# A change to a kernel

A Trainium2 kernel in raw Bass. Each change is traced through the code before it is run; then its result is given, and at the end why.

## The inputs

From the reference program:

~~~python
D_MODEL = 1024
BATCH = 1
SEQ = 256
DEPTH = 1
DEC_BATCH = 8
DEC_SEQ = 4
PAST_LEN = 2048
PAGE_SIZE = 128
D_RNN = D_MODEL
N_GATE_BLOCKS = 8
GATE_BLOCK = D_RNN // N_GATE_BLOCKS
CONV_A_WIDTH = 4
RG_C = 8.0
D_CONF = D_MODEL
CONF_WIDTH = 31
N_EXPERTS = 32
TOP_K = 4
D_EXPERT = D_MODEL
SWIGLU_LIMIT = 7.0
SWIGLU_ALPHA = 1.702
EPS = 1e-6
D_IN = D_RNN + 2 * D_CONF + 2 * D_MODEL
kernel_name = 'hawk_conformer_moe_parallel_step'
_drawn_inputs = setup_inputs
def setup_inputs(seed: int = 0) -> dict:
    key = jax.random.key(seed)
    ks = jax.random.split(key, 40)
    f32 = jnp.float32
    nrm = lambda k, shape, s: jax.random.normal(k, shape, f32) * s
    L = DEPTH
    lam_u = jax.random.uniform(ks[10], (L, D_RNN), f32, minval=0.9, maxval=0.999)
    lam_s = lam_u ** (1.0 / RG_C)
    return {
        'x_prompt': nrm(ks[0], (BATCH, SEQ, D_MODEL), 1.0),
        'x_sample': nrm(ks[1], (DEC_BATCH, DEC_SEQ, D_MODEL), 1.0),
        'state_conv_a': nrm(ks[2], (L, DEC_BATCH, CONV_A_WIDTH - 1, D_RNN), 1.0),
        'state_h': nrm(ks[3], (L, DEC_BATCH, D_RNN), 0.5),
        'state_conf': nrm(ks[4], (L, DEC_BATCH, CONF_WIDTH - 1, D_CONF), 0.5),
        'g_mix': 1.0 + nrm(ks[5], (L, D_MODEL), 0.02),
        'w_in': nrm(ks[6], (L, D_MODEL, D_IN), D_MODEL ** -0.5),
        'w_conv_a': nrm(ks[7], (L, CONV_A_WIDTH, D_RNN), CONV_A_WIDTH ** -0.5),
        'b_conv_a': nrm(ks[8], (L, D_RNN), 0.02),
        'w_rg_a': nrm(ks[9], (L, N_GATE_BLOCKS, GATE_BLOCK, GATE_BLOCK), GATE_BLOCK ** -0.5),
        'b_rg_a': nrm(ks[11], (L, D_RNN), 0.02),
        'w_rg_x': nrm(ks[12], (L, N_GATE_BLOCKS, GATE_BLOCK, GATE_BLOCK), GATE_BLOCK ** -0.5),
        'b_rg_x': nrm(ks[13], (L, D_RNN), 0.02),
        'rg_lambda': jnp.log(lam_s) - jnp.log1p(-lam_s),
        'w_conf_dw': nrm(ks[14], (L, CONF_WIDTH, D_CONF), CONF_WIDTH ** -0.5),
        'b_conf_dw': nrm(ks[15], (L, D_CONF), 0.02),
        'g_conf_ln': 1.0 + nrm(ks[16], (L, D_CONF), 0.02),
        'b_conf_ln': nrm(ks[17], (L, D_CONF), 0.02),
        'w_conf_pw': nrm(ks[18], (L, D_CONF, D_MODEL), D_CONF ** -0.5),
        'b_conf_pw': nrm(ks[19], (L, D_MODEL), 0.02),
        'w_out': nrm(ks[20], (L, D_MODEL, D_MODEL), D_MODEL ** -0.5),
        'g_ffn': 1.0 + nrm(ks[21], (L, D_MODEL), 0.02),
        'w_router': nrm(ks[22], (L, D_MODEL, N_EXPERTS), D_MODEL ** -0.5),
        'b_router': nrm(ks[23], (L, N_EXPERTS), 0.01),
        'w_gate': nrm(ks[24], (L, N_EXPERTS, D_MODEL, D_EXPERT), D_MODEL ** -0.5),
        'b_gate': nrm(ks[25], (L, N_EXPERTS, D_EXPERT), 0.02),
        'w_up': nrm(ks[26], (L, N_EXPERTS, D_MODEL, D_EXPERT), D_MODEL ** -0.5),
        'b_up': nrm(ks[27], (L, N_EXPERTS, D_EXPERT), 0.02),
        'w_down': nrm(ks[28], (L, N_EXPERTS, D_EXPERT, D_MODEL), D_EXPERT ** -0.5),
        'b_down': nrm(ks[29], (L, N_EXPERTS, D_MODEL), 0.02),
        'g_final': 1.0 + nrm(ks[30], (D_MODEL,), 0.02),
    }
def setup_inputs(seed=0):
    import zlib
    import numpy as np
    out = dict(_drawn_inputs(seed))
    spreads = {}
    factors = {'b_rg_a': 12.833,
     'b_conf_ln': 3.131,
     'b_router': 3.109,
     'b_gate': 6.605,
     'b_up': 8.0,
     'b_down': 6.285,
     'g_final': 21.28,
     'b_rg_x': 5.056}
    for name, (base, spread) in spreads.items():
        noise = np.random.default_rng([zlib.crc32(name.encode()), seed]).standard_normal(out[name].shape)
        drawn = base * np.exp(spread * noise) if base else spread * noise
        out[name] = __import__('jax').numpy.asarray(drawn.astype(out[name].dtype))
    for name, factor in factors.items():
        out[name] = (out[name] * factor).astype(out[name].dtype)
    return out
~~~

## The kernel

This version passes the check below. Parts that the changes do not touch are left out, as marked.

~~~python
from contextlib import ExitStack
import numpy as np
import concourse.bass as bass
from concourse import mybir
from concourse.alu_op_type import AluOpType as ALU
ACT = mybir.ActivationFunctionType
F32 = mybir.dt.float32
BF16 = mybir.dt.bfloat16
I32 = mybir.dt.int32
AX_X = mybir.AxisListType.X
P = 128
D = 1024
NT = D // P
T_P = 256
SEQS, STEPS = 8, 4
T_S = SEQS * STEPS
T = T_P + T_S
TILES = 3
T_PAD = TILES * P
KA, KC = 4, 31
HA, HC = KA - 1, KC - 1
E = 32
CAP = 64
# ... lines 24 to 26 left out
W_DW, W_CA, B_CA, B_RA, B_RX, LAM, B_DW, G_LN, B_LN, B_PW = 0, 31, 35, 36, 37, 38, 39, 40, 41, 42
# ... lines 28 to 32 left out
TILE_ORDER = (2, 0, 1)
BK_GU, BK_D, BK_X, BK_SEL, BK_HT, BK_OUT = 0, 2, 3, 4, 5, 6
# ... lines 35 to 56 left out
JOBS = mixer_jobs()
JOB = {name: j for j, (name, _) in enumerate(JOBS)}
def emptied_before(j, who):
    return sum(w == who for _, w in JOBS[:j + 1])
def build(nc, A, O):
    with ExitStack() as ctx:
        def sb(name, shape, dt=F32):
            return ctx.enter_context(nc.sbuf_tensor(name, shape, dt))
        def sem(name):
            return ctx.enter_context(nc.semaphore(name))
        ring = sb("ring", [P, SLOTS, SLOT])
        acc = sb("acc", [P, TILES, D])
        par = sb("par", [P, NT, N_PAR])
        w_rg = sb("w_rg", [P, 2, NT, P])
        w_rt = sb("w_rt", [P, NT, E])
        b_rt = sb("b_rt", [P, E])
        g_mix = sb("g_mix_c", [P, NT])
        g_ffn = sb("g_ffn_c", [P, NT])
# ... lines 75 to 80 stand in the diff
        stat = sb("stat", [P, 8 * TILES])
        lamw = sb("lamw", [P, 6, NT])
        lg = sb("lg", [P, TILES, E + 4])
        lgr = sb("lgr", [P, TILES, E + 4])
        top = sb("top", [P, TILES, 8])
        mask = sb("mask", [P, TILES, E])
        mask_h = sb("mask_h", [P, TILES, E], BF16)
        comb = sb("comb", [P, TILES, E])
        rank = sb("rank", [P, TILES, E])
        rnk2 = sb("rnk2", [P, TILES, E])
        counts = sb("counts", [P, E + 1], I32)
        cntf = sb("cntf", [P, E + 1])
        WS = 21504
        ws = sb("ws", [P, WS])
        at = [0]
        def take(words):
            at[0] += words
            assert at[0] <= WS, at
            return ws[:, at[0] - words:at[0]]
# ... lines 100 to 130 left out
        st_x = ig_w[:, 0:2 * D].rearrange("p (b d) -> p b d", b=2)
        v_new = ig_w[:, 2 * D:2 * D + NT * T_S].rearrange("p (c t) -> p c t", c=NT)
        xa_new = ga_w[:, TW + 2 * D:TW + 2 * D + NT * SEQS * HA].rearrange("p (c t) -> p c t", c=NT)
        silu = [vx_w[:, TW + c * T:TW + (c + 1) * T] for c in range(NT - 1)] + [sg_w[:, T:2 * T]]
        v_sum = xc_w[:, 2 * T_S * KC:2 * T_S * KC + T]
        v_sq = silu[0:NT - 1] + [sg_w[:, 0:T]]
        at[0] = 0
        h_tok = take(TILES * D).rearrange("p (i d) -> p i d", i=TILES)
        h_cm_w = take(NT * T_PAD)
        h_cm = h_cm_w.rearrange("p (k t) -> p k t", k=NT)
# ... lines 141 to 152 stand in the diff
        u_e = take(D)[0:CAP]
        hid = take(D)[0:CAP]
# ... lines 155 to 164 stand in the diff
        def bank(j):
            return ps[:, j % 8, :]
        s_x = [sem(f"x{i}_loaded") for i in range(TILES)]
        s_par = sem("params_loaded")
        s_sta = sem("conv_a_and_h_state_loaded")
# ... lines 170 to 177 stand in the diff
        s_wrg = sem("gate_blocks_loaded")
        landed = [sem(f"slot{s}_landed") for s in range(SLOTS)]
        used = sem("chunks_used")
        filled = sem("psum_filled")
# ... lines 182 to 184 left out
        s_const = sem("constants_ready")
        s_seed = sem("constant_seeds_ready")
# ... lines 187 to 211 left out
        s_m = sem("merged_ready")
        s_hn = sem("h_normed")
        s_split = sem("h_parts_cast")
        s_rest = sem("h_rest_ready")
# ... lines 216 to 221 left out
        s_pick = sem("gate_up_bias_picks_ready")
        s_pickd = sem("down_bias_picks_ready")
# ... lines 224 to 238 left out
        s_add = sem("output_added")
# ... lines 240 to 278 left out
        def more_pieces(eng, most, piece, before=None, after=None):
# ... lines 280 to 292 left out
        with nc.Block() as block:
            @block.sync
            def _(sp):
                for i in range(2):
                    sp.dma_start(acc[:, i, :], A["x_prompt"][0, i * P:(i + 1) * P, :]).then_inc(s_x[i], 16)
                sp.wait_ge(s_zero, 1)
                sp.dma_start(acc[0:T_S, 2, :], flat(A["x_sample"])).then_inc(s_x[2], 16)
                for n in range(MIX_CHUNKS):
                    if n == 1:
                        sp.dma_start(sta_rows[0:SEQS * HA, :], flat(A["state_conv_a"][0])).then_inc(s_sta, 16)
                        sp.dma_start(sta_rows[SEQS * HA:SEQS * KA, :], A["state_h"][0]).then_inc(s_sta, 16)
                        sp.dma_start(stc_rows[0:SEQS * HC // 2],
                                     flat(A["state_conf"][0]).rearrange("(h p) d -> p h d", h=2)).then_inc(s_stc, 16)
                        sp.wait_ge(s_par, 160)
                    if n == 4:
                        for m, name in enumerate(("w_rg_a", "w_rg_x")):
                            sp.dma_start(w_rg[:, m], A[name][0].rearrange("n c d -> c n d")).then_inc(s_wrg, 16)
                        sp.dma_start(w_rt[:], A["w_router"][0].rearrange("(p k) e -> p k e", k=NT)).then_inc(s_rt, 16)
                        sp.dma_start(b_rt[:], A["b_router"].to_broadcast([P, E])).then_inc(s_rt, 16)
                        sp.dma_start(g_ffn[:], A["g_ffn"][0].rearrange("(p k) -> p k", k=NT)).then_inc(s_rt, 16)
                    if n >= SLOTS:
                        sp.wait_ge(filled, JOB[LAST_FILL[n - SLOTS]] + 1)
                    for h in range(2):
                        if n < 10:
                            c = w_in_cols(n, h)
                            dst = slot_half(n, h).rearrange("p (k n) -> p k n", k=NT)
                            sp.dma_start(dst, w_in[:, :, c:c + 256]).then_inc(landed[n % SLOTS], 16)
                        elif n < 12:
                            k = 4 * (n - 10) + 2 * h
                            dst = slot_half(n, h).rearrange("p (k n) -> p k n", k=2)
                            sp.dma_start(dst, w_pw[:, k:k + 2, :]).then_inc(landed[n % SLOTS], 16)
                        else:
                            dst = slot_half(n, h).rearrange("p (k n) -> p k n", k=4)
                            cols = slice((n - 12) * 512, (n - 11) * 512)
                            sp.dma_start(dst, w_out[:, 4 * h:4 * h + 4, cols]).then_inc(landed[n % SLOTS], 16)
                def load(e, m, slot, kind, q):
                    if type(m) is int and m < SLOTS:
                        sp.wait_ge(filled, JOB[LAST_FILL[MIX_CHUNKS - SLOTS + m]] + 1)
                    else:
                        sp.wait_ge(used, m - SLOTS + 1)
                    for h in range(2):
# ... lines 334 to 338 left out
                        sp.dma_start(dst, src).then_inc(landed[slot], 16)
# ... lines 340 to 343 left out
                sp.wait_ge(filled, JOB["i7"] + 1)
                for k in range(2):
                    sp.dma_start(early_down[k], w_down[EARLY, :, k * D:(k + 1) * D]).then_inc(s_early, 16)
# ... lines 347 to 349 left out
                sp.wait_ge(filled, JOB["ho1"] + 1)
                sp.wait_ge(s_m, NT)
                for h in range(2):
# ... lines 353 to 360 stand in the diff
                load_early(3)
                sp.wait_ge(filled, JOB["logits1"] + 1)
                load_early(2)
                sp.wait_ge(s_split, 3 * TILES)
                for h in range(2):
                    sp.dma_start(spare[:, h * HALF:(h + 1) * HALF],
# ... lines 367 to 386 left out
                more_pieces(sp, most, load_piece, after=lambda: sp.wait_ge(s_fin, 2 * TILES))
                for i in range(TILES):
                    sp.wait_ge(s_fin, i + 1)
                    dst = O[0][0, i * P:(i + 1) * P, :] if i < 2 else flat(O[1])
                    sp.dma_start(dst, h_tok[0:min(P, T - i * P), i, :]).then_inc(s_end, 16)
                sp.wait_ge(s_end, 48)
            @block.gpsimd
            def _(pool):
                pool.memset(ident[:], 0.0).then_inc(s_seed, 1)
                pool.memset(tri[:], 1.0).then_inc(s_seed, 1)
                pool.memset(ones[:], 1.0 / D).then_inc(s_const, 1)
                pool.memset(ones_h[:], 1.0).then_inc(s_const, 1)
                pool.wait_ge(s_seed, 1)
                pool.affine_select(out=ident[:], in_=ident[:], compare_op=ALU.not_equal, fill=1.0, base=0,
                                   pattern=[[-1, P]], channel_multiplier=1).then_inc(s_const, 1)
                pool.wait_ge(s_seed, 2)
                pool.affine_select(out=tri[:], in_=tri[:], compare_op=ALU.is_gt, fill=0.0, base=0,
# ... lines 404 to 409 stand in the diff
                    pool.dma_start(par_rows[r:r + n, :], A[name][0] if n > 1 else A[name]).then_inc(s_par, 16)
                for c in range(0, NT, 2):
# ... lines 412 to 418 left out
                    if c == 0:
                        pool.wait_ge(empt_v, EV("par"))
                        pool.wait_ge(empt_a, EA("stc3"))
                        pool.wait_ge(filled, JOB["sta"] + 1)
                    else:
                        pool.wait_ge(s_conv, (c - 2) * (KC + 2) + CONV_MID)
                    for cc in (c, c + 1):
# ... lines 426 to 428 left out
                        for t in range(STEPS):
                            ins = pool.tensor_tensor(taps_s[:, cc % 2, :, t, :], v[:, :, t:t + KC], w, ALU.mult)
                        ins.then_inc(s_tap, 1)
                pool.dma_start(O[7][0][:, 0:HC - STEPS, :], A["state_conf"][0][:, STEPS:HC, :]).then_inc(s_store, 16)
# ... lines 433 to 447 left out
                for c in range(1, NT):
# ... lines 449 to 452 left out
                    pool.tensor_tensor(v_sum, vc[:, 0, :] if c == 1 else v_sum, vc[:, c, :], ALU.add).then_inc(s_vsum, 1)
                for c in range(1, NT):
                    pool.wait_ge(s_sqv, c + 1)
                    if c > 1:
                        pool.wait_ge(s_vsq, c - 1)
                    pool.tensor_tensor(v_sq[0], v_sq[0], v_sq[c], ALU.add).then_inc(s_vsq, 1)
# ... lines 459 to 474 stand in the diff
            @block.scalar
            def _(act):
                act.dma_start(g_mix[:], A["g_mix"][0].rearrange("(p k) -> p k", k=NT)).then_inc(s_gain, 16)
                act.wait_ge(s_const, 1)
                act.activation(stat[:, 8 * TILES - 1:], ones[:, 0:1], ACT.Sqrt)
                def empty(name):
                    act.wait_ge(filled, JOB[name] + 1)
                    return bank(JOB[name])
                def square(i, dst, sums):
                    act.activation(dst, acc[:, i, :], ACT.Square, accum_out=stat[:, sums + i:sums + i + 1]).then_inc(s_sq, 1)
# ... lines 485 to 495 left out
                for k in range(0, NT, 2):
                    act.activation(hn[:, k, :], empty(f"hn{k}")[:, 0:T], ACT.Copy, scale=g_mix[:, k:k + 1]).then_inc(empt_a, 1)
                for c in range(NT):
                    z = empty(f"va{c}")
                    act.copy(vx[:, c, HC:HC + T_P], z[:, 0:T_P])
                    act.copy(vx[:, c, HC + T_P:].rearrange("p (s t) -> p s t", s=SEQS)[:, :, HC:],
                             z[:, T_P:T].rearrange("p (s t) -> p s t", s=SEQS)).then_inc(empt_a, 1)
# ... lines 503 to 505 left out
                    act.activation(sg[:, c % 2, :], z[:, 0:T], ACT.Sigmoid).then_inc(empt_a, 1)
# ... lines 507 to 515 left out
                for c in range(NT):
                    z = empty(f"xa{c}")
                    act.copy(xa[:, c, HA:HA + T_P], z[:, 0:T_P])
                    act.copy(xa[:, c, HA + T_P:].rearrange("p (s t) -> p s t", s=SEQS)[:, :, HA:],
                             z[:, T_P:T].rearrange("p (s t) -> p s t", s=SEQS)).then_inc(empt_a, 1)
                for c in range(4):
                    act.activation(gate_a[:, c, :], empty(f"ga{c}")[:, 0:T], ACT.Sigmoid).then_inc(empt_a, 1)
                for name, st, b, r in (("vp", st_v, 0, HC), ("vs", st_v, 1, T_S), ("xp", st_x, 0, HA),
                                       ("xs", st_x, 1, SEQS * HA)):
                    for h in range(2):
                        act.copy(st[0:r, b, h * 512:(h + 1) * 512], empty(f"{name}{h}")[0:r, :]).then_inc(empt_a, 1)
                for c in range(4, NT):
                    act.activation(gate_a[:, c, :], empty(f"ga{c}")[:, 0:T], ACT.Sigmoid).then_inc(empt_a, 1)
# ... lines 529 to 532 left out
                for c in range(4):
                    act.activation(gate_b[:, c, :], empty(f"gb{c}")[:, 0:T], ACT.Sigmoid).then_inc(empt_a, 1)
# ... lines 535 to 537 left out
                for c in range(NT):
                    act.activation(silu[c], vc[:, c, :], ACT.Sigmoid, scale=par[:, c, G_LN:G_LN + 1],
                                   bias=par[:, c, B_LN:B_LN + 1]).then_inc(s_sil, 1)
                for c in (4, 5, 6, 7):
                    act.activation(gate_b[:, c, :], empty(f"gb{c}")[:, 0:T], ACT.Sigmoid).then_inc(empt_a, 1)
                for c in range(NT):
                    act.activation(rt[:, c, :], empty(f"r{c}")[:, 0:T], ACT.Sigmoid,
                                   bias=par[:, c, B_RA:B_RA + 1]).then_inc(empt_a, 1)
                    act.activation(ig[:, c, :], empty(f"i{c}")[:, 0:T], ACT.Sigmoid,
                                   bias=par[:, c, B_RX:B_RX + 1]).then_inc(empt_a, 1)
# ... lines 548 to 557 left out
                act.wait_ge(s_m, NT)
                for h in range(2):
                    act.copy(st_h[0:1 + SEQS, h * 512:(h + 1) * 512], empty(f"ho{h}")[0:1 + SEQS, :]).then_inc(empt_a, 1)
                for n, i in enumerate(TILE_ORDER):
                    act.wait_ge(empt_v, EV(f"out{i}1" if i < 2 else "out2"))
                    square(i, h_tok[:, i, :], 12)
                    root(i, TILES + n + 1, 15)
                    act.wait_ge(s_hn, n + 1)
# ... lines 566 to 572 stand in the diff
                def turned(k, b):
                    act.wait_ge(s_htp, k + 1)
                    act.copy(hid_t[:, b, :, :], ps[:, BK_HT, :].rearrange("p (k s) -> p k s", k=NT)).then_inc(s_hts, 1)
# ... lines 576 to 580 left out
                def selection(g):
                    act.wait_ge(s_stp, g + 1)
                    act.copy(sel_t, ps[:, BK_SEL, 0:T_PAD]).then_inc(s_sts, 1)
                def output(k, d, last_chunk, bk=BK_D):
# ... lines 585 to 588 left out
                    for h in range(2):
                        ins = act.copy(y_e[d * CAP:(d + 1) * CAP, h * 512:(h + 1) * 512], ps[h * CAP:(h + 1) * CAP, bk, :])
                    ins.then_inc(s_y, 1)
                sigmoid(0)
# ... lines 593 to 598 stand in the diff
                        selection(pair - 1)
                    turned(e - 1, 1 - b)
                    sigmoid(e)
# ... lines 602 to 618 left out
                for i in range(TILES):
                    act.wait_ge(s_add, TILES * (E // 2 - 1) + i + 1)
# ... lines 621 to 631 left out
            def _(pe):
                def fill(name):
                    j = JOB[name]
# ... lines 635 to 637 left out
                        if emptied_before(j - 8, "v"):
                            pe.wait_ge(empt_v, emptied_before(j - 8, "v"))
                    return bank(j)
# ... lines 641 to 647 stand in the diff
                    for i in range(TILES):
                        n = min(P, T - i * P)
                        ins = turn(z[:, i * P:i * P + n], x_tok[0:n, i, k::NT])
                    ins.then_inc(filled, 1)
                def w_in_job(name, n, h, i):
                    w = slot_half(n, h).rearrange("p (k n) -> p k n", k=NT)
                    z = fill(name)
                    for k in range(NT):
                        ins = nc.tensor.matmul(z[:, 0:T], w[:, k, i * P:(i + 1) * P], hn[:, k, :],
                                               start=(k == 0), stop=(k == NT - 1))
                    ins.then_inc(filled, 1)
                def turn_rows():
# ... lines 660 to 663 left out
                    ins.then_inc(filled, 1)
# ... lines 665 to 668 left out
                    ins.then_inc(filled, 1)
                    pe.wait_ge(s_stc, 16)
                    rows = SEQS * HC // 2
                    for i in range(4):
# ... lines 673 to 677 left out
                        ins.then_inc(filled, 1)
# ... lines 679 to 696 left out
                for name, r, src in (("vp", HC, lambda c: vx[:, c, T_P:T_P + HC]),
# ... lines 698 to 700 left out
                    for h in range(2):
# ... lines 702 to 704 left out
                        ins.then_inc(filled, 1)
# ... lines 706 to 708 left out
                nc.tensor.matmul(fill("mean")[:, 0:T], ones[:], v_sum, start=True, stop=True).then_inc(filled, 1)
# ... lines 710 to 712 left out
                nc.tensor.matmul(z[:, 0:T], ones[:], v_sq[0], start=True, stop=True).then_inc(filled, 1)
# ... lines 714 to 716 left out
                for c in range(NT):
                    for m, name in enumerate(("r", "i")):
                        z = fill(f"{name}{c}")
                        nc.tensor.matmul(z[:, 0:T], w_rg[:, m, c, :], xc[:, c, :], start=True, stop=True).then_inc(filled, 1)
# ... lines 721 to 724 left out
                for c in range(NT):
# ... lines 726 to 729 left out
                    ins.then_inc(filled, 1)
                pe.wait_ge(s_hs, 1)
                for h in range(2):
# ... lines 733 to 735 left out
                    ins.then_inc(filled, 1)
# ... lines 737 to 740 left out
                pe.wait_ge(s_m, NT)
                def out_rows(i, halves=(0, 1)):
                    for h in halves:
# ... lines 744 to 747 left out
                        ins.then_inc(filled, 1)
# ... lines 749 to 751 left out
                def turn_h(i, warm=0):
                    keep_warm(fill(f"ht{i}a"), warm)
                    pe.wait_ge(s_hn, TILE_ORDER.index(i) + 1)
                    for h in range(2):
# ... lines 756 to 758 left out
                        ins.then_inc(filled, 1)
                def logits(i, warm=0):
# ... lines 761 to 768 left out
                    ins.then_inc(filled, 1)
# ... lines 770 to 775 left out
                ins.then_inc(filled, 1)
# ... lines 777 to 794 left out
                ins.then_inc(filled, 1)
                def gather(k, b):
                    pe.wait_ge(s_sel, k + 1)
# ... lines 798 to 809 stand in the diff
                    if not (type(k) is int and k < 2):
                        pe.wait_ge(s_gc, k)
# ... lines 812 to 819 stand in the diff
                        for h in range(2):
                            for m in range(2):
                                ins = nc.tensor.matmul(ps[m * CAP:(m + 1) * CAP, bk + h, :], x_e[:, b, 2 * q + t, :],
# ... lines 823 to 825 left out
                def gate_up_chunk(b, q, slot, fill, bk=BK_GU, last=None):
                    pe.wait_ge(landed[slot], fill)
                    gate_up_rows(b, q, ring[:, slot, :], q == 3 if last is None else last, bk).then_inc(used, 1)
# ... lines 829 to 848 left out
                def turn_hidden(k):
                    for t in range(NT):
                        ins = turn(ps[:, BK_HT, t * CAP:(t + 1) * CAP], hid[:, t::NT])
                    ins.then_inc(s_htp, 1)
                def down_bias(k, b, bk=BK_D):
                    pe.wait_ge(s_hts, k + 1)
                    pe.wait_ge(s_pickd, k + 1)
                    if not (type(k) is int and k == 0):
                        if bk == BK_D:
                            pe.wait_ge(s_y, k)
# ... lines 859 to 866 stand in the diff
                            ins = nc.tensor.matmul(ps[h * CAP:(h + 1) * CAP, bk, :], hid_t[:, b, k, :],
                                                   w[:, h * 512:(h + 1) * 512], start=False, stop=(k == NT - 1))
                    return ins
                def down_chunk(b, q, slot, fill, bk=BK_D):
                    pe.wait_ge(landed[slot], fill)
                    down_rows(b, 4 * q, [ring[:, slot, t * D:(t + 1) * D] for t in range(4)], bk).then_inc(used, 1)
                def down(k, b, slots, fills):
# ... lines 874 to 876 left out
                def spread_tile(k, g, i, rows=P, bk=None):
                    if i == 0:
                        pe.wait_ge(s_y, k + 1)
                        pe.wait_ge(s_sts, g + 1)
                    if bk is None:
# ... lines 882 to 890 stand in the diff
                def fills_from(m0, n, e=0):
                    return [landed_by(m0 + q, e) for q in range(n)]
                assert JOB["rank"] % 8 != BK_X
# ... lines 894 to 901 stand in the diff
                slots, fills = slots_from(0, 7), fills_from(0, 7)
                gate_up_bias(0, 0)
                pe.wait_ge(s_xe, 1)
# ... lines 905 to 907 left out
                gate_up_bias(1, 1, BK_OUT)
                pe.wait_ge(s_xe, 2)
                gate_up_chunk(1, 0, slots[3], fills[3], BK_OUT)
                pe.wait_ge(s_first, 32)
                gate_up_rows(0, 0, first_gu, True).then_inc(s_gu0, 1)
                for q in range(1, 4):
                    gate_up_chunk(1, q, slots[3 + q], fills[3 + q], BK_OUT)
# ... lines 915 to 920 stand in the diff
                        return slots_from(chunk(e, 0), n), fills_from(chunk(e, 0), n)
                    first = 2 if chunk is gu_chunk else 1
                    return slots_from(chunk(first, 0), n), fills_from(chunk(first, 0), n, since)
# ... lines 924 to 961 left out
                pe.wait_ge(s_add, TILES * (E // 2 - 1))
# ... lines 963 to 965 left out
                def piece(e, n, r):
                    k, g = E + n, E // 2 + n
                    pe.wait_ge(s_add, TILES * g)
# ... lines 969 to 978 left out
            def _(dve):
                steps = [0]
                def link(ins):
                    steps[0] += 1
                    ins.then_inc(ord_v, 1)
                    dve.wait_ge(ord_v, steps[0])
                def full(name):
                    dve.wait_ge(filled, JOB[name] + 1)
                    return bank(JOB[name])
                V = nc.vector
                V.memset(acc[:, 2, :], 0.0).then_inc(s_zero, 1)
# ... lines 990 to 992 left out
                def mean_square(i, n, sums):
                    m = sums + 3 + i
                    dve.wait_ge(s_sq, n)
                    V.tensor_scalar(stat[:, m:m + 1], stat[:, m - 3:m - 2], 1.0 / D, EPS, ALU.mult, ALU.add).then_inc(s_ms, 1)
# ... lines 997 to 1004 left out
                for i in range(TILES):
                    inv = inverse_root(i, i + 1, 0)
# ... lines 1007 to 1031 left out
                def convolve(c, taps, hist, src, dst, w_row, b_row, done):
# ... lines 1033 to 1035 left out
                    for j in range(taps):
                        for n in range(4):
# ... lines 1038 to 1045 left out
                            else:
                                dve.wait_ge(done, base + (4 * (j - 1) + n + 1))
                                V.scalar_tensor_tensor(y, x, w, y, ALU.mult, ALU.add).then_inc(done, 1)
                with dve.Fori(0, NT // 2) as half:
# ... lines 1050 to 1052 left out
                    for j in range(KC):
                        past = 0
                        if j == KC // 2:
                            dve.wait_ge(s_tap, c + 2)
                            for n in range(2):
                                V.tensor_reduce(vc[:, c + n, T_P:].rearrange("p (s t) -> p s t", s=SEQS),
                                                taps_s[:, n], AX_X, ALU.add).then_inc(s_conv, 1)
                            for n in range(2):
                                dve.wait_ge(s_conv, base + (CONV_MID - 3 + n))
                                V.tensor_scalar(vc[:, c + n, T_P:], vc[:, c + n, T_P:], par[:, c + n, B_DW:B_DW + 1], None,
                                                ALU.add).then_inc(s_conv, 1)
# ... lines 1064 to 1066 left out
                        for n in range(2):
                            w = par[:, c + n, W_DW + j:W_DW + j + 1]
                            x, y = vx[:, c + n, j:j + T_P], vc[:, c + n, 0:T_P]
                            if j == 0:
                                V.tensor_scalar(y, x, w, par[:, c + n, B_DW:B_DW + 1], ALU.mult, ALU.add).then_inc(s_conv, 1)
                            else:
                                dve.wait_ge(s_conv, base + (2 * (j - 1) + n + 1 + (past if j != KC // 2 else 0)))
                                V.scalar_tensor_tensor(y, x, w, y, ALU.mult, ALU.add).then_inc(s_conv, 1)
# ... lines 1075 to 1078 left out
                V.tensor_tensor(vc[:, :, :], vc[:, :, :], mean, ALU.subtract).then_inc(empt_v, 1)
# ... lines 1080 to 1083 left out
                V.tensor_scalar(sg[:, 0, :], full("var")[:, 0:T], EPS, None, ALU.add).then_inc(empt_v, 1)
                dve.wait_ge(s_root, TILES + 1)
                link(V.reciprocal(sg[:, 0, :], sg[:, 1, :]))
                inv = sg[:, 0, :].unsqueeze(1).to_broadcast([P, NT, T])
                V.tensor_tensor(vc[:, :, :], vc[:, :, :], inv, ALU.mult).then_inc(s_ln, 1)
# ... lines 1089 to 1098 left out
                V.scalar_tensor_tensor(xc[:, :, :], aa[:, :, :], 1.0, rt[:, :, :], ALU.add, ALU.mult).then_inc(s_w, 1)
# ... lines 1100 to 1109 left out
                V.tensor_tensor_scan(xc_w, xa_w[:, 0:TW], ig_w, 0.0, ALU.mult, ALU.add).then_inc(s_hs, 1)
                dve.wait_ge(s_hs, 1)
                link(V.tensor_tensor(gate_a[:, :, :], gate_a[:, :, :], xc[:, :, :], ALU.mult))
                for c in range(NT):
                    V.scalar_tensor_tensor(mt[:, c, :], full(f"pw{c}")[:, 0:T], par[:, c, B_PW:B_PW + 1], gate_b[:, c, :],
                                           ALU.add, ALU.mult).then_inc(empt_v, 1)
                    dve.wait_ge(empt_v, EV(f"pw{c}"))
                    V.tensor_tensor(mt[:, c, :], mt[:, c, :], gate_a[:, c, :], ALU.add).then_inc(s_m, 1)
                gain = g_ffn[:, :].unsqueeze(2).to_broadcast([P, NT, P])
                def complete(i, halves=(0, 1)):
                    if i == 2:
                        z = full("out2")
                        for c in range(4):
                            a = acc[0:T_S, 2, c * 256:(c + 1) * 256]
                            ins = V.tensor_tensor(a, z[c * T_S:(c + 1) * T_S, 0:256], a, ALU.add)
                        ins.then_inc(empt_v, 1)
                        return
                    for h in halves:
                        a = acc[:, i, h * 512:(h + 1) * 512]
# ... lines 1129 to 1135 stand in the diff
                        V.tensor_tensor(h_cm[:, 4 * h:4 * h + 4, i * P:(i + 1) * P], z, gain[:, 4 * h:4 * h + 4, :],
                                        ALU.mult).then_inc(empt_v, 1)
                def choose(i):
                    V.tensor_tensor(lg[:, i, 0:E], full(f"logits{i}")[:, 0:E], b_rt[:], ALU.add).then_inc(empt_v, 1)
                    dve.wait_ge(empt_v, EV(f"logits{i}"))
                    link(V.max(top[:, i, :], lg[:, i, :]))
                    V.tensor_scalar(stat[:, i:i + 1], top[:, i, 0:1], -1.0, None, ALU.mult).then_inc(s_neg, 1)
                    dve.wait_ge(s_neg, TILE_ORDER.index(i) + 1)
                    link(V.memset(top[:, i, 4:8], -3.0e38))
                    link(V.match_replace(lgr[:, i, :], top[:, i, :], lg[:, i, :], 3.0e38))
# ... lines 1146 to 1163 left out
                take_turned(1)
                choose(1)
                z = full("rank")
# ... lines 1167 to 1180 stand in the diff
                    for i in range(TILES):
# ... lines 1182 to 1188 stand in the diff
                    z = ps[:, BK_X, :].rearrange("p (k s) -> p k s", k=NT)
                    V.tensor_tensor(x_e[:, b, :, :], z, gains, ALU.mult).then_inc(s_xe, 1)
                def pair_ps(m, k):
                    bk = BK_OUT if type(k) is int and k == 1 else BK_GU
                    return ps[m * CAP:(m + 1) * CAP, bk:bk + 2, :].rearrange("p h n -> p (h n)")
# ... lines 1194 to 1202 left out
                def hidden(k):
                    dve.wait_ge(s_uc, k + 1)
                    dve.wait_ge(s_gc, k + 1)
                    if not (type(k) is int and k == 0):
                        dve.wait_ge(s_htp, k)
                    V.scalar_tensor_tensor(hid, u_e, 1.0, g_e, ALU.add, ALU.mult).then_inc(s_prod, 1)
# ... lines 1209 to 1223 stand in the diff
                link(V.tensor_copy(cntf[:, 0:E], z[:, TILES * E:(TILES + 1) * E]))
                link(V.tensor_reduce(cntf[:, E:E + 1], cntf[:, 0:E], AX_X, ALU.max))
                V.tensor_copy(counts[:, :], cntf[:, :]).then_inc(s_cnt, 1)
                V.tensor_copy(rnk2[:, :, :], rank[:, :, :]).then_inc(empt_v, 1)
                dve.wait_ge(empt_v, EV("rank"))
                take_inputs(0, 0)
                dve.wait_ge(s_exp, TILES)
                link(V.tensor_tensor(comb[:, :, :], comb[:, :, :], mask[:, :, :], ALU.mult))
                link(V.tensor_reduce(stat[:, 3:6], comb[:, :, :], AX_X, ALU.add))
                link(V.tensor_scalar(stat[:, 3:6], stat[:, 3:6], 1.0e-30, None, ALU.max))
# ... lines 1234 to 1270 left out
                def next_ranks(r):
                    dve.wait_ge(s_cnt, r)
                    V.tensor_scalar(rnk2[:, :, :], rnk2[:, :, :], -float(CAP), None, ALU.add).then_inc(s_cnt, 1)
                def piece(e, n, r):
                    k = E + n
                    dve.wait_ge(s_cnt, r + 1)
                    select(e, 0, rnk2)
                    take_inputs(k, 0)
                    clamp_gate(k, N_CHUNKS + 6 * n + 3)
# ... lines 1280 to 1286 stand in the diff
                def norm_again():
                    dve.wait_ge(s_fin, TILES)
                    V.memset(stat[:, 12:13], 0.0).then_inc(s_sum, 1)
# ... lines 1290 to 1317 left out
~~~

## The check

Each version is built for the chip and then run in the instruction-level simulator with its race detector on. The run must end, and the outputs must be finite and agree with the reference within bounds. A version can fail by a data race, a semaphore race, a deadlock, NaN or inf, wrong values, a read of memory that it has not written, or a refusal by the build. The simulator fills memory that was never written with NaN and refuses most reads of bytes that still belong to an earlier tile. The race detector takes semaphore waits and drains, with what follows from them, as order. Queue order serves between TensorE's matmuls and transposes, except in the row-tile case below; on another engine it does not order a compute instruction's write after an earlier compute instruction's read, whatever the distance. It also counts as data races, when nothing orders them, two engines on one PSUM bank and 32-partition quadrant, reads included; two matmuls from different row tiles of one tiling mode into one bank and quadrant; and two Pool instructions in which different Q7 cores both read or both write the same 16 partitions, the cores being counted from each operand's start partition. A wait on an engine's compute instruction covers its earlier compute instructions. Most reads of SBUF or PSUM bytes last written under another tensor's name are refused, padding included.

## Change 1, to the kernel above

~~~diff
--- before.py
+++ after.py
@@ -75,6 +75,7 @@
         ident = sb("ident", [P, P])
         ones = sb("ones", [P, P])
         slot_no = sb("slot_no", [P, CAP])
+        bias_rows = sb("bias_rows", [P, E], BF16)
         tri = sb("tri", [P, P], BF16)
         ones_h = sb("ones_h", [P, P], BF16)
         h0 = sb("h0", [P, NT, SEQS])
@@ -141,12 +142,16 @@
         spare = ws[:, 0:SLOT]
         g_fin = ws[:, SLOT:SLOT + D]
         w_rg_w = w_rg[:].rearrange("p m c n -> p (m c n)")
-        h_split = take(3 * TILES * D // 2).bitcast(BF16).rearrange("p (s i d) -> p s i d", s=3, i=TILES)
-        x_e = take(2 * NT * CAP).rearrange("p (b k s) -> p b k s", b=2, k=NT)
+        h_split = take(3 * 2 * D // 2).bitcast(BF16).rearrange("p (s i d) -> p s i d", s=3, i=2)
+        h_rows = take(D // 2).bitcast(BF16)
+        x_e_w = take(2 * NT * CAP)
+        x_e = x_e_w.rearrange("p (b k s) -> p b k s", b=2, k=NT)
         hid_t_w = take(2 * NT * CAP)
         hid_t = hid_t_w.rearrange("p (b k s) -> p b k s", b=2, k=NT)
         st_h = hid_t_w[:, 0:D]
         y_e = take(D)
+        bias = take(3 * D // 2).bitcast(BF16).rearrange("p (m d) -> p m d", m=3)
+        raw_bias = [y_e, x_e_w, y_e]
         first_gu = ws[:, at[0]:at[0] + SLOT]
         g_e = take(D)[0:CAP]
         sig_e = take(D)[0:CAP]
@@ -155,10 +160,8 @@
         sel = take(2 * TILES * CAP // 2).bitcast(BF16).rearrange("p (b i s) -> p b i s", b=2, i=TILES)
         sel_w = take(TILES * 2 * CAP).rearrange("p (i d s) -> p i d s", i=TILES, d=2)
         sel_t = take(T_PAD)
-        pick = take(2 * 3 * CAP).rearrange("p (b m s) -> p b m s", b=2, m=3)
+        pick = take(2 * 2 * CAP // 2).bitcast(BF16).rearrange("p (b m s) -> p b m s", b=2, m=2)
         spare_row = take(D)
-        at[0] = max(at[0], WS - D)
-        bias = take(D)
         early_down = [w_rg_w[:, 0:D], w_rg_w[:, D:2 * D], ws[:, SLOT + D:SLOT + 2 * D], spare_row]
         early_down += [spare[:, k * D:(k + 1) * D] for k in range(4)]
         ps = ctx.enter_context(nc.psum_tensor("ps", [P, 8, 512], F32))
@@ -170,8 +173,9 @@
         s_stc = sem("conf_state_loaded")
         s_gain = sem("g_mix_loaded")
         s_rt = sem("router_and_g_ffn_loaded")
-        s_bias = sem("bias_loaded")
-        s_bz = sem("rows_without_bias_cleared")
+        s_bias = [sem(f"{n}_bias_loaded") for n in ("gate", "up", "down")]
+        s_part = sem("bias_parts_steps")
+        s_btab = sem("bias_tables_ready")
         s_gfin = sem("g_final_loaded")
         s_early = sem("early_down_rows_loaded")
         s_first = sem("first_chunk_loaded")
@@ -353,8 +357,6 @@
                     sp.dma_start(first_gu[:, h * HALF:(h + 1) * HALF], (w_gate, w_up)[h][0, :, 0:HALF]).then_inc(s_first, 16)
                 load_gu(1, 1)
                 sp.wait_ge(filled, JOB["out11"] + 1)
-                for m, name in enumerate(("b_gate", "b_up", "b_down")):
-                    sp.dma_start(bias[m * E:(m + 1) * E, :], A[name][0]).then_inc(s_bias, 16)
                 load_gu(1, 2)
                 def load_early(k):
                     sp.dma_start(early_down[k], w_down[EARLY, :, k * D:(k + 1) * D]).then_inc(s_early, 16)
@@ -404,6 +406,10 @@
                                    pattern=[[1, P]], channel_multiplier=-1).then_inc(s_const, 1)
                 pool.iota(slot_no[:], [[1, CAP]], base=0, channel_multiplier=0,
                           allow_small_or_imprecise_dtypes=True).then_inc(s_const, 1)
+                pool.wait_ge(s_const, 5)
+                pool.tensor_tensor(cntf[:, 0:E], ident[:, 0:E], ident[:, E:2 * E], ALU.add).then_inc(s_seed, 1)
+                pool.wait_ge(s_seed, 3)
+                pool.tensor_tensor(bias_rows[:], cntf[:, 0:E], ident[:, 2 * E:3 * E], ALU.add).then_inc(s_const, 1)
                 for name, r, n in (("w_conf_dw", W_DW, KC), ("w_conv_a", W_CA, KA), ("b_conv_a", B_CA, 1),
                                    ("b_rg_a", B_RA, 1), ("b_rg_x", B_RX, 1), ("rg_lambda", LAM, 1), ("b_conf_dw", B_DW, 1),
                                    ("g_conf_ln", G_LN, 1), ("b_conf_ln", B_LN, 1), ("b_conf_pw", B_PW, 1)):
@@ -459,16 +465,45 @@
                 pool.wait_ge(empt_a, EA("ho1"))
                 pool.dma_start(O[3][0], st_h[0:1, :]).then_inc(s_store, 16)
                 pool.dma_start(O[6][0], st_h[1:1 + SEQS, :]).then_inc(s_store, 16)
-                for n, i in enumerate(TILE_ORDER):
-                    if n == 2:
-                        pool.wait_ge(filled, JOB["out11"] + 1)
-                        pool.wait_ge(s_rest, 4)
-                        pool.memset(bias[3 * E:, :], 0.0).then_inc(s_bz, 1)
-                        pool.wait_ge(s_bz, 1)
+                def load_bias(m):
+                    for r in range(3):
+                        pool.dma_start(raw_bias[m][r * E:(r + 1) * E, :],
+                                       A[("b_gate", "b_up", "b_down")[m]][0]).then_inc(s_bias[m], 16)
+                def split_bias(m):
+                    pool.wait_ge(s_bias[m], 48)
+                    for s in range(3):
+                        n = (3 - s) * E
+                        ins = pool.tensor_copy(bias[0:n, m, :], raw_bias[m][0:n, :])
+                        if s == 2:
+                            ins.then_inc(s_btab, 1)
+                            break
+                        ins.then_inc(s_part, 1)
+                        pool.wait_ge(s_part, 4 * m + 2 * s + 1)
+                        n -= E
+                        pool.tensor_tensor(raw_bias[m][0:n, :], raw_bias[m][0:n, :], bias[0:n, m, :],
+                                           ALU.subtract).then_inc(s_part, 1)
+                        pool.wait_ge(s_part, 4 * m + 2 * s + 2)
+                def rest(n, i):
                     pool.wait_ge(filled, JOB[f"ht{i}b"] + 1)
                     for s in range(2):
                         pool.wait_ge(s_split, 3 * n + s + 1)
-                        pool.tensor_tensor(h_tok[:, i, :], h_tok[:, i, :], h_split[:, s, i, :], ALU.subtract).then_inc(s_rest, 1)
+                        rows = P if i < 2 else (2 - s) * T_S
+                        part = h_split[:, s, i, :] if i < 2 else h_rows[0:rows, :]
+                        h = h_tok[0:rows, i, :]
+                        pool.tensor_tensor(h, h, part, ALU.subtract).then_inc(s_rest, 1)
+                pool.wait_ge(s_m, NT)
+                load_bias(0)
+                load_bias(1)
+                pool.memset(bias[3 * E:, :, :], 0.0)
+                pool.memset(h_rows[3 * T_S:, :], 0.0)
+                split_bias(0)
+                pool.wait_ge(s_btab, 1)
+                load_bias(2)
+                rest(0, TILE_ORDER[0])
+                split_bias(1)
+                rest(1, TILE_ORDER[1])
+                rest(2, TILE_ORDER[2])
+                split_bias(2)
                 pool.wait_ge(filled, JOB["logits1"] + 1)
                 pool.dma_start(g_fin, A["g_final"].rearrange("(a d) -> a d", a=1).to_broadcast([P, D])).then_inc(s_gfin, 16)
                 pool.wait_ge(s_store, N_STORES)
@@ -566,7 +601,9 @@
                     for s in range(3):
                         if s:
                             act.wait_ge(s_rest, 2 * n + s)
-                        act.copy(h_split[:, s, i, :], h_tok[:, i, :]).then_inc(s_split, 1)
+                        rows = P if i < 2 else (3 - s) * T_S
+                        part = h_split[:, s, i, :] if i < 2 else h_rows[0:rows, :]
+                        act.copy(part, h_tok[0:rows, i, :]).then_inc(s_split, 1)
                 for n, i in enumerate(TILE_ORDER):
                     act.wait_ge(s_neg, n + 1)
                     act.activation(comb[:, i, :], lg[:, i, 0:E], ACT.Exp, bias=stat[:, i:i + 1]).then_inc(s_exp, 1)
@@ -593,6 +630,7 @@
                 act.wait_ge(s_store, N_STORES)
                 turned(0, 0)
                 sigmoid(1)
+                act.wait_ge(s_btab, 3)
                 output(0, 0, d_chunk(0, 1))
                 def expert(e, b, pair):
                     if b == 0:
@@ -641,7 +679,7 @@
                 def turn(dst, src):
                     k = src.shape[0]
                     return nc.tensor.transpose(dst, src, ident[0:k, 0:k])
-                pe.wait_ge(s_const, 5)
+                pe.wait_ge(s_const, 6)
                 pe.wait_ge(s_xn, TILES)
                 for k in range(NT):
                     z = fill(f"hn{k}")
@@ -798,12 +836,12 @@
                     if not (type(k) is int and k == 0):
                         pe.wait_ge(s_xe, k)
                     for t in range(NT):
-                        n = 0
+                        z = ps[:, BK_X, t * CAP:(t + 1) * CAP]
                         for s in range(3):
-                            for i in range(TILES):
-                                ins = nc.tensor.matmul(ps[:, BK_X, t * CAP:(t + 1) * CAP], h_split[:, s, i, t::NT],
-                                                       sel[:, b, i, :], start=(n == 0), stop=(n == 3 * TILES - 1))
-                                n += 1
+                            for i in range(2):
+                                nc.tensor.matmul(z, h_split[:, s, i, t::NT], sel[:, b, i, :],
+                                                 start=(s == 0 and i == 0), stop=False)
+                        ins = nc.tensor.matmul(z, h_rows[:, t::NT], sel[:, b, 2, :], start=False, stop=True)
                     ins.then_inc(s_xg, 1)
                 def gate_up_bias(k, b, bk=BK_GU):
                     pe.wait_ge(s_pick, k + 1)
@@ -812,8 +850,8 @@
                         pe.wait_ge(s_uc, k)
                     for h in range(2):
                         for m in range(2):
-                            nc.tensor.matmul(ps[m * CAP:(m + 1) * CAP, bk + h, :], pick[:, b, m, :],
-                                             bias[:, h * 512:(h + 1) * 512], start=True, stop=False)
+                            nc.tensor.matmul(ps[m * CAP:(m + 1) * CAP, bk + h, :], pick[:, b, 0, :],
+                                             bias[:, m, h * 512:(h + 1) * 512], start=True, stop=False)
                 def gate_up_rows(b, q, w, last=False, bk=BK_GU):
                     w = w.rearrange("p (m k n) -> p m k n", m=2, k=2)
                     for t in range(2):
@@ -859,8 +897,8 @@
                         else:
                             pe.wait_ge(s_xe, k + 1)
                     for h in range(2):
-                        nc.tensor.matmul(ps[h * CAP:(h + 1) * CAP, bk, :], pick[:, b, 2, :],
-                                         bias[:, h * 512:(h + 1) * 512], start=True, stop=False)
+                        nc.tensor.matmul(ps[h * CAP:(h + 1) * CAP, bk, :], pick[:, b, 1, :],
+                                         bias[:, 2, h * 512:(h + 1) * 512], start=True, stop=False)
                 def down_rows(b, k0, rows, bk=BK_D):
                     for k, w in enumerate(rows, k0):
                         for h in range(2):
@@ -882,9 +920,14 @@
                         bk = BK_OUT
                         if not (type(g) is int and g == 0 and i == 0):
                             pe.wait_ge(s_add, TILES * g + i)
-                    for h in range(2):
-                        ins = nc.tensor.matmul(ps[:, bk + h, :], sel_t[0:rows, i * P:(i + 1) * P],
-                                               y_e[0:rows, h * 512:(h + 1) * 512], start=True, stop=True)
+                    if i < 2 or rows < P:
+                        for h in range(2):
+                            ins = nc.tensor.matmul(ps[:, bk + h, :], sel_t[0:rows, i * P:(i + 1) * P],
+                                                   y_e[0:rows, h * 512:(h + 1) * 512], start=True, stop=True)
+                    else:
+                        for c in range(4):
+                            ins = nc.tensor.matmul(ps[c * T_S:(c + 1) * T_S, bk, 0:256], sel_t[:, 2 * P:T],
+                                                   y_e[:, c * 256:(c + 1) * 256], start=True, stop=True)
                     ins.then_inc(s_sc, 1)
                 def slots_from(m0, n):
                     return [slot_of(m0 + q) for q in range(n)]
@@ -894,8 +937,7 @@
                 pe.wait_ge(empt_v, EV("logits1"))
                 keep_warm(ps[:, BK_X, :], 6)
                 pe.wait_ge(s_split, 3 * TILES)
-                pe.wait_ge(s_bz, 1)
-                pe.wait_ge(s_bias, 48)
+                pe.wait_ge(s_btab, 2)
                 gather(0, 0)
                 pe.wait_ge(empt_v, EV("rank"))
                 keep_warm(ps[:, BK_GU, :], 4)
@@ -915,6 +957,7 @@
                 hidden_ready(0)
                 turn_hidden(0)
                 gather(2, 0)
+                pe.wait_ge(s_btab, 3)
                 down(0, 0, slots_from(d_chunk(0, 0), 2), fills_from(d_chunk(0, 0), 2))
                 def ring_place(chunk, e, n, since):
                     if type(e) is int:
@@ -1129,7 +1172,12 @@
                         V.tensor_tensor(a, full(f"out{i}{h}"), a, ALU.add).then_inc(empt_v, 1)
                 def norm(i):
                     inv = inverse_root(i, TILES + TILE_ORDER.index(i) + 1, 12)
-                    V.tensor_scalar(h_tok[:, i, :], acc[:, i, :], inv, None, ALU.mult).then_inc(s_hn, 1)
+                    ins = V.tensor_scalar(h_tok[:, i, :], acc[:, i, :], inv, None, ALU.mult)
+                    if i == 2:
+                        link(ins)
+                        for r in range(1, 3):
+                            ins = V.tensor_copy(h_tok[r * T_S:(r + 1) * T_S, 2, :], h_tok[0:T_S, 2, :])
+                    ins.then_inc(s_hn, 1)
                 def take_turned(i):
                     for h in range(2):
                         z = full(f"ht{i}{'ab'[h]}")[:, :].rearrange("p (k t) -> p k t", k=4)
@@ -1167,14 +1215,14 @@
                 zr = z[:, 0:TILES * E].rearrange("p (i e) -> p i e", i=TILES)
                 link(V.scalar_tensor_tensor(rank[:, :, :], zr, 1.0, mask[:, :, :], ALU.add, ALU.mult))
                 link(V.tensor_scalar(rank[:, :, :], rank[:, :, :], -1.0, None, ALU.add))
-                picks = ident[:, :].rearrange("p (m e) -> p m e", e=E)
+                for r in range(1, 3):
+                    ins = V.tensor_copy(rank[r * T_S:(r + 1) * T_S, 2, :], rank[0:T_S, 2, :])
+                link(ins)
                 def select(e, b, ranks):
                     for i in range(TILES):
                         ins = V.tensor_scalar(sel[:, b, i, :], slot_no[:, :], ranks[:, i, bass.ds(e, 1)], None, ALU.is_equal)
                     ins.then_inc(s_sel, 1)
-                    for m in range(2):
-                        ins = V.tensor_copy(pick[:, b, m, :], picks[:, m, bass.ds(e, 1)].to_broadcast([P, CAP]))
-                    ins.then_inc(s_pick, 1)
+                    V.tensor_copy(pick[:, b, 0, :], bias_rows[:, bass.ds(e, 1)].to_broadcast([P, CAP])).then_inc(s_pick, 1)
                 def select_weighted(e, d, g, ranks):
                     if d == 0 and not (type(g) is int and g == 0):
                         dve.wait_ge(s_stp, g)
@@ -1182,7 +1230,7 @@
                         ins = V.tensor_scalar(sel_w[:, i, d, :], slot_no[:, :], ranks[:, i, bass.ds(e, 1)],
                                               comb[:, i, bass.ds(e, 1)], ALU.is_equal, ALU.mult)
                     ins.then_inc(s_selw, 1)
-                    V.tensor_copy(pick[:, d, 2, :], picks[:, 2, bass.ds(e, 1)].to_broadcast([P, CAP])).then_inc(s_pickd, 1)
+                    V.tensor_copy(pick[:, d, 1, :], bias_rows[:, bass.ds(e, 1)].to_broadcast([P, CAP])).then_inc(s_pickd, 1)
                 gains = g_ffn[:, :].unsqueeze(2).to_broadcast([P, NT, CAP])
                 def take_inputs(k, b):
                     dve.wait_ge(s_xg, k + 1)
@@ -1209,15 +1257,21 @@
                     dve.wait_ge(s_prod, k + 1)
                     dve.wait_ge(s_sig, k + 1)
                     V.tensor_tensor(hid, hid, sig_e, ALU.mult).then_inc(s_hid, 1)
-                def add_tile(g, i, bk=BK_OUT):
+                def add_tile(g, i, bk=BK_OUT, whole=False):
                     dve.wait_ge(s_sc, TILES * g + (i + 1))
                     if not (type(g) is int and g == 0):
                         dve.wait_ge(s_add, TILES * g + (i - TILES + 1))
-                    V.tensor_tensor(acc[:, i, :], ps[:, bk:bk + 2, :].rearrange("p h n -> p (h n)"),
-                                    acc[:, i, :], ALU.add).then_inc(s_add, 1)
-                def add_output(g):
+                    if i < 2 or whole:
+                        ins = V.tensor_tensor(acc[:, i, :], ps[:, bk:bk + 2, :].rearrange("p h n -> p (h n)"),
+                                              acc[:, i, :], ALU.add)
+                    else:
+                        for c in range(4):
+                            a = acc[0:T_S, 2, c * 256:(c + 1) * 256]
+                            ins = V.tensor_tensor(a, ps[c * T_S:(c + 1) * T_S, bk, 0:256], a, ALU.add)
+                    ins.then_inc(s_add, 1)
+                def add_output(g, whole=False):
                     for i in range(TILES):
-                        add_tile(g, i)
+                        add_tile(g, i, whole=whole)
                 select(0, 0, rank)
                 select(1, 1, rank)
                 z = full("rank")
@@ -1280,7 +1334,7 @@
                     clamp_up(k)
                     hidden(k)
                     select_weighted(e, 0, E // 2 + n, rnk2)
-                    add_output(E // 2 + n)
+                    add_output(E // 2 + n, True)
                 def norm_rows(i, n):
                     V.scalar_tensor_tensor(h_tok[:, i, :], acc[:, i, :], inverse(i, n, 0), g_fin, ALU.mult,
                                            ALU.mult).then_inc(s_fin, 1)
~~~

### Trace

1. Hunks in order.
 - New `bias_rows` [P, 32] BF16.
 - `ws` repacked: `h_split` i=2, `h_rows`, `x_e_w`, bf16 `bias` with 3 tables, `raw_bias`, `pick` bf16 with m=2. Old `bias` at the end of `ws` is gone.
 - `s_bias` becomes a list; `s_bz` goes; `s_part`, `s_btab` arrive.
 - sync's bias loads are removed.
 - Pool builds `bias_rows` through `cntf`.
 - Pool loads and splits biases; `rest` handles tile 2 by rows.
 - Scalar writes `h_rows` and waits `s_btab` 3.
 - PE: `s_const` 6, gather with `h_rows`, bf16 bias matmuls, four-quadrant spread for tile 2, `s_btab` waits.
 - DVE: row copies of `h_tok` and `rank`, new picks, four-quadrant `add_tile`, `whole`.

2. Layout of `ws` in words.
 - `h_tok` 0–3072, `h_cm` 3072–6144, `h_split` 3072 words to 9216, `h_rows` to 9728, `x_e_w` to 10752, `hid_t_w`/`st_h` to 11776, `y_e` to 12800, `bias` 1536 words to 14336.
 - The four work tiles reach 18432, under `first_gu` 14336–18432 (SLOT is 8·256·2 = 4096). Then `sel` 18624, `sel_w` 19008, `sel_t` 19392, `pick` 128 words to 19520, `spare_row` 20544.
 - That is below WS = 21504, so the assertion holds.

3. SBUF total, bytes per partition; SLOTS and N_PAR are left out.
 - With 6 slots and 43 parameters: ring 98304, acc 12288, par 1376, w_rg 8192, w_rt 1024, b_rt 128, gains 64, ident and ones 1024, slot_no 256, tri, ones_h and h0 768.
 - stat 96, lamw 192, lg and lgr 864, top 96, mask 384, mask_h 192, comb, rank and rnk2 1152, counts and cntf 264, ws 86016. This gives 212680 before and 212744 after.
 - The Trainium skill's SBUF page gives about 208 KiB usable, 212992. The 64 new bytes fit on these assumptions, even with small padding; the limit is approximate.

4. Does an early write hit mixer data that is still read?
 - After `s_m` reaches NT, and `ho1` is filled and emptied, `gate_a` and `xc` are finished with; `mt` is still read by the out jobs. Its address is left out.
 - The old code wrote these during those jobs: `st_h` at 11776–12800, `first_gu` at 13824–17920, tile 2 of `h_tok` (2048–3072), and tile 2 of `h_split` at 7168, 8704 and 10240. An `mt` of 8·288 = 2304 fp32 words fits no gap below 17920 except between writes to `h_cm`, whose tile-2 columns are spread across it.
 - So `mt`, if it is in `ws`, lies above 17920. The old bias load at 20480 waited for `out11`, which agrees.
 - New early writes `h_rows`, `x_e_w`, `st_h`, `y_e`, `bias` all end at 14336. Only `first_gu`'s extension 17920–18432 could touch it; an `mt` at the end of the pack starts near 19200. No printed line shows an overlap; a small doubt remains.

5. `bias_rows`.
 - Pool's five constants raise `s_const` to 5; `pool.wait_ge(s_const, 5)` sees `ident` complete. The sum goes to `cntf`, `s_seed` 3, waited, then `bias_rows`, `s_const` 6.
 - Row p has a one at column p mod 32 for p < 96; rows 96–127 are zero.
 - PE's `wait_ge(s_const, 6)` precedes every fill, so DVE's later read of `bias_rows` and write of `cntf` are ordered through `filled`.

6. `split_bias(m)`, m = 0.
 - Three 32-row copies land, 48. Copy 96 rows → `s_part` 1, waited; subtract 64 rows → 2, waited; copy 64 → 3; subtract 32 → 4; copy 32 → `s_btab` 1. For m = 1 the waits are 5..8, m = 2 gives 9..12. They match.
 - Rows 64–95 hold the high part, 32–63 the middle, 0–31 the low; a pick with three ones sums them to about fp32.
 - Each overwrite follows a waited read.

7. Pool core rule: the memsets start at partition 96, so other cores than those of a 128-row instruction serve those partitions. Is `rest(1, 0)` (128 rows) ordered after them? `s_part` 1 is waited before it, and a wait on a Pool compute instruction covers Pool's earlier compute instructions. The earlier 128-row `v_sq` adds precede `filled` of `var`, which lies behind the `ho1` wait. Closed.

8. Reuse of the raw buffers.
 - `load_bias(2)` rewrites `y_e` after `s_btab` 1, when the gate table is done.
 - `x_e_w` is last read before `s_btab` 2; PE waits 2 before `gather(0, 0)`, and DVE writes `x_e` only after `s_xg`.
 - `y_e` is rewritten by `output(0, 0, …)` after `act.wait_ge(s_btab, 3)`; PE waits 3 before `down(0, …)`. `hid_t` is still guarded by `act.wait_ge(s_store, N_STORES)` against the `st_h` stores.

9. Tile 2 parts.
 - `norm(2)` writes all rows, `link` waits, two copies put rows 0–31 at 32 and 64; `s_hn` sits on the last. Starts at 32 and 64 with 32 rows are quadrant moves.
 - Scalar copies 96 rows; Pool subtracts 64; Scalar copies 64; Pool subtracts 32; Scalar copies 32. `s_rest` and `s_split` counts stay 2 and 3 per tile, each waited by the other side.
 - `h_rows[96:]` is zeroed under the same `s_btab` 2 wait.

10. Does `rank` agree with this?
 - The linked copies repeat rows 0–31 of tile 2 at 32 and 64, so `sel[:, b, 2, :]` picks all three parts of a token. `gather` sums 6 matmuls of `h_split` and one of `h_rows`, `start` only at s = 0, i = 0, and `stop` on the last.
 - Duplicate rows in `h_tok` give nonzero padded logits; the lines that clear the mask are left out. Even with no clearing, padded tokens follow real ones in rank, `h_rows` rows 96+ are zero, and their weights reach only output rows that are not stored. Values hold either way.

11. Spread of tile 2.
 - With rows = P, lhsT `sel_t[:, 256:288]` is 128×32 and `y_e` chunk c is 128×256, output quadrant c of bank `bk`.
 - The PSUM page makes a zero region bank × quadrant, so each `start=True` leaves the other quadrants alone. All four share the full-K row tile.
 - `add_tile` reads the same quadrants into `acc[0:32, 2, …]`, one PSUM operand each, as `complete(2)` does. `s_add` sits on the last.
 - A piece adds with `whole=True`; its PE call (left out) must pass fewer than 128 rows, which the parameter `rows` and 64 slots imply.

12. Picks and biases: `pick[:, b, 0, :]` serves gate and up with `bias[:, m, …]`, `pick[:, b, 1, :]` serves down with `bias[:, 2, …]`. Both operands are bf16, the output is fp32 PSUM. Semaphore places are unchanged.

13. Cycle? Pool's `split_bias(2)` needs `s_split` up to 8, which Scalar gives before its `s_btab` 3 wait. `rest` needs `ht` jobs, and PE waits `s_btab` only after the logits. DMA waits depend on nothing later. No cycle.

14. Weighing: every printed count and order closes. The riskiest new access is the early Pool load and memset over mixer bytes, closed by `pool.wait_ge(s_m, NT)` with the `ho1` wait before it. Remaining doubts are the unseen address of `mt` against `first_gu` and the tight space. The forecast is a pass.

Verdict before the run: it passes the check (chance of passing: 82 in 100).

### Result

The version passed the check. It also gave the right result on a Trainium2 chip.

## Why change 1 passed

A near version failed with a semaphore race:

~~~text
SemaphoreRace: Pool (I-545) waits for semaphore $108 bias_loaded >= 48, which can be met by Pool (I-536) (incremented it to 16), Pool (I-537) (incremented it to 32), Pool (I-538) (incremented it to 48) and also by Pool (I-539) (incremented it to 64), Pool (I-540) (incremented it to 80), Pool (I-541) (incremented it to 96): on hardware the wait may pass after either.
~~~

From that version to this one (the hunks that bear on the fault; 5 others are left out):

~~~diff
--- before.py
+++ after.py
@@ -174,5 +174,5 @@
         s_gain = sem("g_mix_loaded")
         s_rt = sem("router_and_g_ffn_loaded")
-        s_bias = sem("bias_loaded")
+        s_bias = [sem(f"{n}_bias_loaded") for n in ("gate", "up", "down")]
         s_part = sem("bias_parts_steps")
         s_btab = sem("bias_tables_ready")
@@ -469,7 +469,7 @@
                     for r in range(3):
                         pool.dma_start(raw_bias[m][r * E:(r + 1) * E, :],
-                                       A[("b_gate", "b_up", "b_down")[m]][0]).then_inc(s_bias, 16)
+                                       A[("b_gate", "b_up", "b_down")[m]][0]).then_inc(s_bias[m], 16)
                 def split_bias(m):
-                    pool.wait_ge(s_bias, 48 * (m + 1))
+                    pool.wait_ge(s_bias[m], 48)
                     for s in range(3):
                         n = (3 - s) * E
@@ -498,4 +498,5 @@
                 pool.memset(h_rows[3 * T_S:, :], 0.0)
                 split_bias(0)
+                pool.wait_ge(s_btab, 1)
                 load_bias(2)
                 rest(0, TILE_ORDER[0])
~~~

The easiest place to break was the bias loading on the Pool queue. `load_bias(0)` and `load_bias(1)` are both issued before `split_bias(0)`, so six DMAs of 16 can be in flight together. Each table now has its own semaphore: `then_inc(s_bias[m], 16)` and `pool.wait_ge(s_bias[m], 48)`. Only the three copies of table m can raise that count, so 48 means that exactly those three have landed.

In the near version all loads incremented one `bias_loaded`, and the wait was `48 * (m + 1)`. The message names Pool I-545 waiting for 48, which I-536 to I-538 meet, but also I-539 to I-541. From the code, the second three are the loads for m = 1. The deciding rule is the skill's DMA page: a DMA's 16 increments come from engines that finish independently, and two DMAs in flight on one semaphore can fill each other's count. `split_bias(0)` could then read gate rows that have not landed.

`pool.wait_ge(s_btab, 1)` before `load_bias(2)` is also new. `raw_bias` gives gate and down the same `y_e`, so it puts the reload after the last copy from it. The run stopped at the semaphore race, so what the version would do without that wait was not run.

The trace in hindsight. The forecast was right. Step 6 decided it only in part: it counted "Three 32-row copies land, 48" and the `s_part` values, but did not ask whether table 1's three loads could meet table 0's wait. The code closes that with `s_bias[m]`, which step 1 merely listed. Step 8 did close the `y_e` reload by `s_btab` 1. Steps 3 and 4 rested on left-out lines: SLOTS, N_PAR and the address of `mt`; step 11 inferred the row count of a piece's PE call. The pass settles that the build found space and that no race or wrong value arose there in this run.

To carry over. When one DMA load becomes several groups issued together, check that no other group's increments can meet the wait for one group; a cumulative threshold on a shared semaphore does not show which transfers landed when an increment that it does not count is ordered neither after the wait nor after the counted increments.
